# A change to a kernel

A Trainium2 kernel in raw Bass. Each change is traced through the code before it is run; then its result is given, and at the end why.

## The inputs

From the reference program:

~~~python
D_MODEL = 2048
BATCH = 1
SEQ = 1024
DEPTH = 1
CHUNK = 64
EPS = 1e-6
S5_WIDTH = D_MODEL // 2
S5_GROUP = 16
S5_GROUPS = S5_WIDTH // S5_GROUP
S5_STATE = 64
S5_DT_MIN = 1e-3
S5_DT_MAX = 1e-1
RET_HEADS = 8
RET_WIDTH = D_MODEL // 2
RET_V_HEAD = RET_WIDTH // RET_HEADS
RET_QK_HEAD = RET_V_HEAD // 2
RET_QK = RET_HEADS * RET_QK_HEAD
ROPE_BASE = 10000.0
COL_SIZES = (S5_WIDTH, S5_WIDTH, RET_QK, RET_QK, RET_WIDTH, RET_WIDTH, D_MODEL, D_MODEL)
IN_COLS = 2 * S5_WIDTH + 2 * RET_QK + 2 * RET_WIDTH + 2 * D_MODEL
SPLIT_IDX = (S5_WIDTH,
             2 * S5_WIDTH,
             2 * S5_WIDTH + RET_QK,
             2 * S5_WIDTH + 2 * RET_QK,
             2 * S5_WIDTH + 2 * RET_QK + RET_WIDTH,
             2 * S5_WIDTH + 2 * RET_QK + 2 * RET_WIDTH,
             2 * S5_WIDTH + 2 * RET_QK + 2 * RET_WIDTH + D_MODEL)
kernel_name = "hybrid_s5_retention_gated_block"
_drawn_inputs = setup_inputs
def setup_inputs(seed: int = 0) -> dict:
    key = jax.random.key(seed)
    ks = jax.random.split(key, 20)
    f32 = jnp.float32
    nrm = lambda k, s: jax.random.normal(k, s, f32)
    x = nrm(ks[0], (BATCH, SEQ, D_MODEL))
    norm_pre = 1.0 + 0.01 * nrm(ks[1], (DEPTH, D_MODEL))
    w_in = nrm(ks[2], (DEPTH, D_MODEL, IN_COLS)) * D_MODEL ** -0.5
    lam_re = -0.5 + 0.01 * nrm(ks[3], (DEPTH, S5_GROUPS, S5_STATE))
    lam_im = (math.pi * jnp.arange(S5_STATE, dtype=f32))[None, None, :] + 0.01 * nrm(ks[4], (DEPTH, S5_GROUPS, S5_STATE))
    log_step = jax.random.uniform(ks[5], (DEPTH, S5_GROUPS), f32, math.log(S5_DT_MIN), math.log(S5_DT_MAX))
    s5_b_re = nrm(ks[6], (DEPTH, S5_GROUPS, S5_STATE, S5_GROUP)) * (2 * S5_GROUP) ** -0.5
    s5_b_im = nrm(ks[7], (DEPTH, S5_GROUPS, S5_STATE, S5_GROUP)) * (2 * S5_GROUP) ** -0.5
    s5_c_re = nrm(ks[8], (DEPTH, S5_GROUPS, S5_GROUP, S5_STATE)) * (2 * S5_STATE) ** -0.5
    s5_c_im = nrm(ks[9], (DEPTH, S5_GROUPS, S5_GROUP, S5_STATE)) * (2 * S5_STATE) ** -0.5
    s5_d = nrm(ks[10], (DEPTH, S5_WIDTH))
    w_glu = nrm(ks[11], (DEPTH, S5_WIDTH, S5_WIDTH)) * S5_WIDTH ** -0.5
    b_glu = 0.01 * nrm(ks[12], (DEPTH, S5_WIDTH))
    w_proj_s5 = nrm(ks[13], (DEPTH, S5_WIDTH, D_MODEL)) * S5_WIDTH ** -0.5
    w_proj_ret = nrm(ks[14], (DEPTH, RET_WIDTH, D_MODEL)) * RET_WIDTH ** -0.5
    w_out = nrm(ks[15], (DEPTH, D_MODEL, D_MODEL)) * D_MODEL ** -0.5
    norm_post = 1.0 + 0.01 * nrm(ks[16], (DEPTH, D_MODEL))
    return {"x": x, "norm_pre": norm_pre, "w_in": w_in, "lam_re": lam_re, "lam_im": lam_im,
            "log_step": log_step, "s5_b_re": s5_b_re, "s5_b_im": s5_b_im, "s5_c_re": s5_c_re,
            "s5_c_im": s5_c_im, "s5_d": s5_d, "w_glu": w_glu, "b_glu": b_glu,
            "w_proj_s5": w_proj_s5, "w_proj_ret": w_proj_ret, "w_out": w_out, "norm_post": norm_post}
def setup_inputs(seed=0):
    import zlib
    import numpy as np
    out = dict(_drawn_inputs(seed))
    spreads = {}
    factors = {'norm_pre': 10.707,
     'lam_re': 64.0,
     'lam_im': 17.397,
     'log_step': 18.164,
     's5_b_re': 34.561,
     's5_b_im': 33.483,
     's5_c_re': 34.828,
     's5_c_im': 35.524,
     'b_glu': 28.37,
     'norm_post': 46.858}
    for name, (base, spread) in spreads.items():
        noise = np.random.default_rng([zlib.crc32(name.encode()), seed]).standard_normal(out[name].shape)
        drawn = base * np.exp(spread * noise) if base else spread * noise
        out[name] = __import__('jax').numpy.asarray(drawn.astype(out[name].dtype))
    for name, factor in factors.items():
        out[name] = (out[name] * factor).astype(out[name].dtype)
    return out
~~~

## The kernel

This version passes the check below. Parts that the changes do not touch are left out, as marked.

~~~python
import math
from contextlib import ExitStack
import numpy as np
import concourse.bass as bass
from concourse import mybir
F32 = mybir.dt.float32
F32R = mybir.dt.float32r
I32 = mybir.dt.int32
ALU = mybir.AluOpType
ACT = mybir.ActivationFunctionType
AX_X = mybir.AxisListType.X
P = 128
D_MODEL = 2048
# ... lines 14 to 17 left out
GROUP = 16
GROUPS = S5_WIDTH // GROUP
HEADS = 8
V_HEAD = S5_WIDTH // HEADS
QK_HEAD = V_HEAD // 2
ROPE_BASE = 10000.0
HALF = SEQ // 2
COLS = 512
STEP = 8
CHUNKS = SEQ // STEP
HC = CHUNKS // 2
BLOCK = 128
BLOCKS = SEQ // BLOCK
A11, S1, S2, S4, S3, A12, A22 = range(7)
NAMES = ("u", "v", "zr", "zs", "gs0", "gs1", "qk", "glu", "gr0", "gr1",
         "ws0", "ws1", "wr0", "wr1", "out0", "out1")
TILES = (8, 8, 8, 8, 8, 8, 8, 4, 8, 8, 4, 4, 4, 4, 8, 8)
BASE = tuple(7 * sum(TILES[:g]) for g in range(len(TILES) + 1))
# ... lines 36 to 38 left out
GU, GV, GZR, GZS, GGS0, GGS1, GQK, GGLU, GGR0, GGR1, GWS0, GWS1, GWR0, GWR1, GO0, GO1 = range(16)
ROWS_OUT = (GV, GO0, GO1)
OP_BASE = {GU: 0, GO0: 56, GGLU: 112, GWS0: 140, GWR0: 168}
A21_RET = 196
OPS = 200
RING = 3
A_RING = 4
# ... lines 46 to 49 left out
def place(s):
    g = max(i for i in range(len(TILES)) if BASE[i] <= s)
    p, k = divmod(s - BASE[g], TILES[g])
    return g, p, k
def step_of(g, p, k):
    return BASE[g] + p * TILES[g] + k
def ended(s):
# ... lines 57 to 59 left out
    return (g, p) if k == TILES[g] - 1 else None
def ops_of(g):
# ... lines 62 to 67 stand in the diff
def loads_until(g, k):
    return sum(t > k for t in TILES[:g + 1])
def build_program(nc, x, xT, wstream, gain_in, gain_out, b_glu, lam_re, lam_im, log_step,
                  b_ri, b_ir, c_ri, c_ir, d_rep, signs, eye, ones, dmat, zeta, xi,
                  gdec, rope, aops, spill, vrows, turned, m1d, m2d, m3d, out):
    with ExitStack() as ctx:
        def sb(name, shape, dt=F32):
            return ctx.enter_context(nc.sbuf_tensor(name, shape, dt))
        def sem(name):
            return ctx.enter_context(nc.semaphore(name))
        bx = sb("bx", [P, 8, COLS])
        by = sb("by", [P, 8, COLS])
        bz = sb("bz", [P, 8, COLS])
        araw = sb("araw", [P, A_RING, COLS])
        a_hi = sb("a_hi", [P, RING, COLS], F32R)
        a_lo = sb("a_lo", [P, RING, COLS], F32R)
        b_hi = sb("b_hi", [P, RING, COLS], F32R)
        b_lo = sb("b_lo", [P, RING, COLS], F32R)
        keep = sb("keep", [P, 4, 4 * COLS])
        work = sb("work", [P, 23200])
        eye_sb = sb("eye_sb", [P, P])
        ones_sb = sb("ones_sb", [P, P])
# ... lines 90 to 92 left out
        eps_sb = sb("eps_sb", [P, 1])
# ... lines 94 to 100 left out
        psum = ctx.enter_context(nc.psum_tensor("psum", [P, 8, COLS], F32))
        def area(a, n):
            return work[:, a:a + n]
        h_t = area(0, 16384).rearrange("p (i k n) -> p i k n", i=2, k=16)
        s_buf = area(16384, 4096).rearrange("p (k n) -> p k n", k=8)
        small = area(20544, 1024)
        (lam_r, lam_i, step_sb, par_re, par_im, d_sb, s0, s1, s2, s3, s4, s5, s6, s7, s8, s9) = [
            small[:, 64 * n:64 * n + 64] for n in range(16)]
        pow_re = area(21568, 576).rearrange("p (j g) -> p j g", j=9)
        pow_im = area(22144, 576).rearrange("p (j g) -> p j g", j=9)
        window = area(0, 8192).rearrange("p (g i h) -> p g i h", g=GROUPS, i=STEP)
        def by_gh(a):
            return area(a, 1024).rearrange("p (g h) -> p g h", g=GROUPS)
# ... lines 114 to 120 stand in the diff
        m3_tmp = area(18496, 1024).rearrange("p (g t h) -> p g t h", g=8, t=STEP)
# ... lines 122 to 148 left out
        m_t = area(0, 16384).rearrange("p (i k n) -> p i k n", i=2, k=16)
        gate = area(16384, 4096).rearrange("p (s n) -> p s n", s=2)
        def s_out(half):
            return area(20480, 2048) if half else area(16384, 2048)
        o_row = area(0, 16384).rearrange("p (i n) -> p i n", i=8)
        gain_row = area(16384, 2048)
# ... lines 155 to 164 stand in the diff
        a_loaded = [sem(f"a_loaded{r}") for r in range(A_RING)]
# ... lines 166 to 168 left out
        head, split, summed = sem("head"), sem("split"), sem("summed")
# ... lines 170 to 174 left out
        setup_step = sem("setup_step")
# ... lines 176 to 201 left out
        gated, merge_step, state_cleared = sem("gated"), sem("merge_step"), sem("state_cleared")
# ... lines 203 to 213 left out
        def by_step(a):
# ... lines 215 to 220 stand in the diff
        def side_banks(g):
# ... lines 222 to 232 left out
        def op_block(first, n=4):
            return aops[first:first + n].rearrange("k p m -> p k m")
# ... lines 235 to 239 left out
        def _(sp):
# ... lines 241 to 243 left out
            def load_x(q):
                i, first = q // 4, 4 * (q % 4)
                sp.dma_start(h_t[:, i, first:first + 4, :], xT[16 * i + first:16 * i + first + 4].rearrange("k p m -> p k m")
                             ).then_inc(x_loaded[q], 16)
            def load_b11(g, k):
                if g:
                    last = TILES[g - 1] - 1
                    sp.wait_ge(split, 2 * (step_of(g - 1, 6, min(k, last)) + 1))
                sp.dma_start(bx[:, k, :], weights(g, 0, 0, k)).then_inc(bx_loaded[k], 16)
# ... lines 253 to 257 left out
            def load_b22(g, k):
                if g:
                    last = TILES[g - 1] - 1
                    sp.wait_ge(split, 2 * (step_of(g - 1, 6, min(k, last)) + 1))
                sp.dma_start(bz[:, k, :], weights(g, 1, 1, k)).then_inc(bz_loaded[k], 16)
            def load_b21(g, k):
# ... lines 264 to 298 stand in the diff
                    dst = dst.rearrange("p (t c) -> p t c", t=STEP)
# ... lines 300 to 332 left out
            def load_qkv():
                for part, dst in ((0, q_t), (1, k_t)):
                    for a in range(4):
                        for par in range(2):
                            for two in range(2):
                                row = 32 * (2 * (a % 2) + par)
                                src = spill[4, :, 4 * part + 2 * two + a // 2, row:row + 32, :].rearrange("i p m -> p i m")
                                rows = slice(64 * par + 32 * two, 64 * par + 32 * two + 32)
                                sp.dma_start(dst[rows, a, :].rearrange("p (i m) -> p i m", i=2), src).then_inc(qkv_loaded, 16)
                sp.dma_start(v_row, vrows.rearrange("n p m -> p n m")).then_inc(qkv_loaded, 16)
                sp.dma_start(area(16384, 1024), dmat).then_inc(tables_loaded, 16)
                sp.dma_start(zeta_sb, zeta).then_inc(tables_loaded, 16)
# ... lines 345 to 367 stand in the diff
                        load_b21(g4, k4)
                    if p4 == 6 and g4 + 1 < len(TILES):
                        load_b11(g4 + 1, k4)
                        if k4 == TILES[g4] - 1:
                            for more in range(TILES[g4], TILES[g4 + 1]):
                                load_b11(g4 + 1, more)
                if p == 0:
# ... lines 375 to 444 left out
                over = ended(s - 10)
                if over and GWS0 <= over[0] <= GWR1 and over[1] >= 3:
# ... lines 447 to 455 stand in the diff
                    for n in range(2):
                        sp.dma_start(x_ring[:, n, :], x[n]).then_inc(rows_loaded[n], 16)
            sp.wait_ge(split, 2 * STEPS)
# ... lines 459 to 468 left out
        def _(pool):
# ... lines 470 to 477 stand in the diff
            for t in range(STEP - 1):
# ... lines 479 to 517 left out
            for n, op in enumerate((S1, S2, S4, S3)):
                pool.wait_ge(yr_summed, n + 1)
                src = s_ret[n] if n < 3 else y_r[:, 1, 0, :]
                pool.dma_start(op_block(OP_BASE[GWR0] + 4 * op), src.rearrange("p (k m) -> p k m", k=4)).then_inc(yr_ops_stored, 16)
            pool.wait_ge(yr_ops_stored, 4 * 16)
        @block.scalar
        def _(act):
# ... lines 525 to 550 stand in the diff
                    act.wait_ge(bz_loaded[k], 16 * (2 * loads_until(g, k) - 1))
# ... lines 552 to 555 left out
                src = by if p == 4 else bz if p in (3, 5) else bx
# ... lines 557 to 564 stand in the diff
                    act.wait_ge(g_stored[1], 4 * 16)
# ... lines 566 to 682 left out
            def retain():
                act.wait_ge(kept_stored[1], store_until(GGR0, 1))
                act.wait_ge(kept_stored[2], store_until(GGR0, 2))
                for n in range(BLOCKS):
# ... lines 687 to 692 left out
                    for par in range(2):
# ... lines 694 to 696 left out
                        A.activation(o_sq[:, par], o_t[n % 2][:, par], ACT.Square).then_inc(o_squared, 1)
                    for par in range(2):
                        act.wait_ge(osum_full, 2 * n + par + 1)
                        A.activation(o_sq[:, par], psum[:, 6 + par, :].rearrange("p (a n) -> p a n", a=4), ACT.Sqrt,
                                     scale=1.0 / V_HEAD, bias=eps_sb[:, 0:1]).then_inc(ostd_ready, 1)
                act.wait_ge(z_scaled, 16)
# ... lines 703 to 708 stand in the diff
                if over == (GV, 6):
# ... lines 710 to 734 left out
        def _(dve):
            V = nc.vector
            steps = [0]
            def then(ins):
                steps[0] += 1
                ins.then_inc(setup_step, 1)
                dve.wait_ge(setup_step, steps[0])
# ... lines 742 to 746 left out
            def tt(dst, a, b, op):
                then(V.tensor_tensor(dst, a, b, op))
# ... lines 749 to 757 left out
            def exp(dst, arg, n, r, bits):
                ts(r, arg, 89.0, ALU.min, -110.0, ALU.max)
                ts(n, r, 1.0 / math.log(2.0), ALU.mult)
                rint(n, n)
                then(V.scalar_tensor_tensor(r, n, -0.693359375, r, ALU.mult, ALU.add))
                then(V.scalar_tensor_tensor(r, n, 2.12194440e-4, r, ALU.mult, ALU.add))
                poly(dst, r, [1 / 5040, 1 / 720, 1 / 120, 1 / 24, 1 / 6, 0.5, 1.0, 1.0])
                ts(n, n, 127.0, ALU.add, 0.0, ALU.max)
                ts(n, n, 255.0, ALU.min, 8388608.0, ALU.mult)
# ... lines 767 to 778 stand in the diff
                then(V.scalar_tensor_tensor(s2, s1, -half_pi[0], s4, ALU.mult, ALU.add))
                for c in half_pi[1:]:
                    then(V.scalar_tensor_tensor(s2, s1, -c, s2, ALU.mult, ALU.add))
# ... lines 782 to 792 stand in the diff
                ts(s4, s3, -1.0, ALU.mult, 1.0, ALU.add)
                tt(s8, s6, s4, ALU.mult)
                tt(s9, s7, s3, ALU.mult)
                tt(s8, s8, s9, ALU.add)
# ... lines 797 to 802 stand in the diff
                ts(s3, s1, 1.0, ALU.is_equal)
                ts(s4, s1, 2.0, ALU.is_equal)
# ... lines 805 to 833 stand in the diff
                tt(s2, s2, s3, ALU.add)
                tt(par_re, s2, s1, ALU.mult)
                tt(s2, pow_im[:, 1, :], lam_r, ALU.mult)
# ... lines 837 to 842 stand in the diff
                        then(V.tensor_copy(scan_re[rows, r, :], pow_re[rows, 8, par::2]))
                        ts(scan_im[rows, r, :], pow_im[rows, 8, par::2], -1.0 if r else 1.0, ALU.mult)
            def by_group(a):
                return a.unsqueeze(2).broadcast_to([P, GROUPS, GROUP])
            def inputs_scaled(n):
                if n == 0:
                    dve.wait_ge(params_loaded, 4 * 16)
                    then(V.tensor_scalar(cc_p, cc_p, sign_sb[:, 0:1], None, ALU.mult))
                    then(V.tensor_scalar(bb_q, bb_q, sign_sb[:, 1:2], None, ALU.mult))
                elif n == 1:
                    tt(b_tmp, bb_p, by_group(par_im), ALU.mult)
                elif n == 2:
                    tt(bb_p, bb_p, by_group(par_re), ALU.mult)
                elif n == 3:
                    tt(b_tmp2, bb_q, by_group(par_im), ALU.mult)
                elif n == 4:
                    tt(bb_p, bb_p, b_tmp2, ALU.add)
                elif n == 5:
                    tt(bb_q, bb_q, by_group(par_re), ALU.mult)
                elif n == 6:
                    tt(bb_q, bb_q, b_tmp, ALU.subtract)
                else:
                    V.memset(zeros, 0.0).then_inc(zeros_ready, 1)
            def window_part(n):
                part, what = divmod(n, 3)
                gs = slice(8 * part, 8 * part + 8)
                def pows(a):
                    return a[:, 0:8, gs][:, ::-1, :].rearrange("p i g -> p g i").unsqueeze(3).broadcast_to([P, 8, STEP, GROUP])
                def coefs(a):
                    return a[:, gs, :].unsqueeze(2).broadcast_to([P, 8, STEP, GROUP])
                if what == 0:
                    tt(window[:, gs], coefs(bb_p), pows(pow_re), ALU.mult)
                elif what == 1:
                    tt(win_tmp, coefs(bb_q), pows(pow_im), ALU.mult)
                else:
                    V.tensor_tensor(window[:, gs], window[:, gs], win_tmp, ALU.add).then_inc(window_ready, 1)
                    dve.wait_ge(window_ready, part + 1)
            def m3_part(n):
# ... lines 881 to 887 left out
                if what == 0:
# ... lines 889 to 893 left out
                    V.tensor_tensor(stage, coefs(cc_p), pows(pow_re), ALU.mult).then_inc(m3_step, 1)
                elif what == 1:
                    if part:
                        dve.wait_ge(m3_ready, part)
                    V.tensor_tensor(m3_tmp, coefs(cc_q), pows(pow_im), ALU.mult).then_inc(m3_step, 1)
                else:
# ... lines 900 to 907 stand in the diff
                dve.wait_ge(rstd_ready, i + 1)
# ... lines 909 to 916 stand in the diff
# ... lines 917 to 919 left out
                if p == 1:
                    dve.wait_ge(by_loaded[k], 16 * loads_until(g, k))
                    dve.wait_ge(split, 2 * (step_of(g, 0, k) + 1))
# ... lines 923 to 930 left out
                else:
                    dve.wait_ge(bz_loaded[k], 16 * n)
                    dve.wait_ge(split, 2 * (step_of(g, 2, k) + 1))
                    V.tensor_tensor(bx[:, k, :], bz[:, k, :], bx[:, k, :], ALU.subtract).then_inc(summed, 1)
            def rests(s):
                g, p, k = place(s)
# ... lines 937 to 943 stand in the diff
                dve.wait_ge(step_done, step_of(g, p, TILES[g] - 1) + 1)
                b = KEEP[p]
# ... lines 946 to 974 stand in the diff
# ... lines 975 to 1115 left out
            def take_rows(g, p):
                b = KEEP[p]
                i = HALF_OF[b]
                col = COLS * (2 * (g - GO0) + COL_OF[b])
                if p == 6:
                    dve.wait_ge(act_evac, 4 * g + 4)
                else:
# ... lines 1123 to 1129 stand in the diff
            def sum_rows(i):
                dve.wait_ge(out_squared, (32 - 4) + 4 * i)
                V.tensor_reduce(rstd_out[:, 4 * i:4 * i + 4], ssq[:, 4 * i:4 * i + 4, :], AX_X, ALU.add).then_inc(out_sum, 1)
# ... lines 1133 to 1146 left out
            for s in range(STEPS + TAIL):
# ... lines 1148 to 1175 left out
                over = ended(s - 7)
                if over and over[0] == GQK and over[1] >= 3:
                    rotate(over[1])
                if over and over[0] == GGLU and over[1] >= 3:
                    finish_glu(over[1])
# ... lines 1181 to 1221 stand in the diff
                if g == GQK:
# ... lines 1223 to 1254 left out
                            finish_row(n)
# ... lines 1256 to 1268 stand in the diff
                elif p == 1:
                    if g:
                        pe.wait_ge(act_evac, 4 * g)
                    else:
                        pe.wait_ge(std_ready, 2)
# ... lines 1274 to 1412 left out
            for s in range(STEPS):
# ... lines 1414 to 1418 left out
                    outputs()
# ... lines 1420 to 1425 stand in the diff
    scale = QK_HEAD ** -0.5
# ... lines 1427 to 1449 left out
    at = np.cumsum([0, S5_WIDTH, S5_WIDTH, 512, 512, S5_WIDTH, S5_WIDTH, D_MODEL, D_MODEL])
# ... lines 1451 to 1490 left out
def kernel(**inputs):
# ... lines 1492 to 1496 left out
    args["aops"] = nc.dram_tensor("aops", (OPS, P, COLS), F32, kind="Internal").ap()
    args["spill"] = nc.dram_tensor("spill", (7, 2, 8, P, COLS), F32, kind="Internal").ap()
# ... lines 1499 to 1507 left out
~~~

## The check

Each version is built for the chip and then run in the instruction-level simulator with its race detector on. The run must end, and the outputs must be finite and agree with the reference within bounds. A version can fail by a data race, a semaphore race, a deadlock, NaN or inf, wrong values, a read of memory that it has not written, or a refusal by the build. The simulator fills memory that was never written with NaN and refuses most reads of bytes that still belong to an earlier tile.

## Change 1, to the kernel above

~~~diff
--- before.py
+++ after.py
@@ -62,6 +62,15 @@
     if g < GGLU or g in (GGR0, GGR1):
         return OP_BASE[GU]
     return OP_BASE[{GGLU: GGLU, GWS0: GWS0, GWS1: GWS0, GWR0: GWR0, GWR1: GWR0, GO0: GO0, GO1: GO0}[g]]
+def h_order(i, k):
+    if i == 0:
+        return k if k < 8 else 16 + k
+    return 8 + 2 * (k % 8) + k // 8
+def s_order(g, p, k):
+    order = {S1: 0, S2: 1, S4: 2, S3: 3}[p]
+    return 8 * order + k + 1 if g == GU else 32 + 2 * order + k // 4 + 1
+def a_loads(s):
+    return (s - 7 * 8 * (1 if s < BASE[GO0] else 2)) // A_RING + 1
 def sums_before(g, p, k):
     order = {1: 0, 2: 1, 4: 2, 6: 3}
     return 4 * sum(TILES[:g]) + order[p] * TILES[g] + k
@@ -114,7 +123,7 @@
         bb_p, bb_q, b_tmp, b_tmp2, cc_p, cc_q = [by_gh(8192 + 1024 * n) for n in range(6)]
         zeros = area(10240, 1024)
         win_tmp = area(14336, 1024).rearrange("p (g i h) -> p g i h", g=8, i=STEP)
-        powers_tmp = area(14336, 1024).rearrange("p (n g) -> p n g", n=16)
+        powers_tmp = keep[:, 3, 1024:2048].rearrange("p (n g) -> p n g", n=16)
         lags = area(15360, 1024)
         m2_stage = area(16448, 4096).rearrange("p (s n) -> p s n", s=8)
         m3_stage = [area(16448 + 1024 * n, 1024).rearrange("p (g t h) -> p g t h", g=8, t=STEP) for n in range(2)]
@@ -155,10 +164,12 @@
         x_ring = area(18432, 4096).rearrange("p (s n) -> p s n", s=2)
         x_late = [by[:, 0:4, :], by[:, 4:8, :], bz[:, 0:4, :], bz[:, 4:8, :]]
         sq_ring = keep[:, 0:2, :]
-        rstd = keep[:, 2, 0:1024].rearrange("p (i n) -> p i n", i=2)
+        rstd = keep[:, 3, 0:1024].rearrange("p (i n) -> p i n", i=2)
         consts_loaded, rates_loaded, params_loaded = sem("consts_loaded"), sem("rates_loaded"), sem("params_loaded")
         x_loaded = [sem(f"x_loaded{q}") for q in range(8)]
-        squared, sums_done = sem("squared"), sem("sums_done")
+        squared, folded, sums_done = sem("squared"), sem("folded"), sem("sums_done")
+        powers_ready = sem("powers_ready")
+        s_kept = [sem(f"s_kept{n}") for n in range(2)]
         eps_ready, std_ready, rstd_ready = sem("eps_ready"), sem("std_ready"), sem("rstd_ready")
         h_ready, s_ready = sem("h_ready"), sem("s_ready")
         op_stored = [sem(f"op_stored{p}") for p in range(7)]
@@ -215,6 +226,20 @@
             return a.rearrange("p (n t c) -> p n t c", n=4, t=STEP)
         def token_as_step(a):
             return a.rearrange("p n (c t) -> p n t c", t=STEP)
+        def left(s):
+            g, p, k = place(s)
+            if g not in (GU, GO0):
+                return araw[:, s % A_RING, :]
+            whole = m_t if g == GO0 else h_t
+            if p == A11:
+                return whole[:, 0, k, :]
+            if p == A12:
+                return whole[:, 0, 8 + k, :]
+            if p == A22:
+                return whole[:, 1, 8 + k, :]
+            if p == S3:
+                return whole[:, 1, k, :]
+            return s_out(k // 4)[:, COLS * (k % 4):COLS * (k % 4) + COLS] if g == GO0 else s_buf[:, k, :]
         def main_banks(g):
             a = 4 * (g % 2)
             return psum[:, a:a + 4, :]
@@ -264,35 +289,37 @@
                 sp.wait_ge(split, 2 * (step_of(g, 4, k) + 1))
                 sp.dma_start(bz[:, k, :], weights(g, 1, 0, k)).then_inc(bz_loaded[k], 16)
             def store_ops(g, p):
-                last = g == GO0
                 for n in range(2):
                     ks = slice(4 * n, 4 * n + 4)
-                    src = h_t if not last else m_t
+                    whole = m_t if g == GO0 else h_t
                     if p in (A11, A12, A22):
                         i, first = (1, 8) if p == A22 else (0, 8 if p == A12 else 0)
-                        if not last:
-                            sp.wait_ge(h_ready, 16 * i + first + 4 * n + 4)
+                        src = whole[:, i, first + 4 * n:first + 4 * n + 4, :]
+                        if g == GU:
+                            sp.wait_ge(h_ready, h_order(i, first + 4 * n + 3) + 1)
                         else:
                             sp.wait_ge(gated, {A11: 11, A12: 15, A22: 16}[p])
-                        sp.dma_start(op_block(OP_BASE[g] + 8 * p + 4 * n), src[:, i, first + 4 * n:first + 4 * n + 4, :]
-                                     ).then_inc(op_stored[p], 16)
                     else:
-                        order = {S1: 0, S3: 1, S2: 2, S4: 3}[p]
-                        sp.wait_ge(s_ready, (8 if last else 0) + 2 * order + n + 1)
-                        if p == S3:
-                            src = src[:, 1, ks, :]
-                        elif last:
-                            src = s_out(n).rearrange("p (k m) -> p k m", k=4)
-                        else:
-                            src = s_buf[:, ks, :]
-                        sp.dma_start(op_block(OP_BASE[g] + 8 * p + 4 * n), src).then_inc(op_stored[p], 16)
+                        src = whole[:, 1, ks, :]
+                        if p != S3:
+                            src = s_out(n).rearrange("p (k m) -> p k m", k=4) if g == GO0 else s_buf[:, ks, :]
+                        sp.wait_ge(s_ready, s_order(g, p, 4 * n + 3))
+                    done = s_kept[n] if p in (S1, S2) else op_stored[p]
+                    sp.dma_start(op_block(OP_BASE[g] + 8 * p + 4 * n), src).then_inc(done, 16)
+            def ops_kept(g, p):
+                uses = 2 if g == GO0 else 1
+                if p in (S1, S2):
+                    for n in range(2):
+                        sp.wait_ge(s_kept[n], 32 * uses - (16 if p == S1 else 0))
+                else:
+                    sp.wait_ge(op_stored[p], 32 * uses)
             def load_a(s):
                 g, p, k = place(s)
                 if s >= A_RING:
                     sp.wait_ge(split, 2 * (s - A_RING + 1))
                 dst = araw[:, s % A_RING, :]
-                if g in (GU, GO0):
-                    sp.wait_ge(op_stored[p], 64 if g == GO0 else 32)
+                if g in (GV, GO1) and k == 0:
+                    ops_kept(g - 1, p)
                 if g == GGLU and p in (A11, A12, A22):
                     i, j = (1, 4 + k) if p == A22 else (0, 4 + k if p == A12 else k)
                     src = turned[8 + j].rearrange("(t q c) -> q t c", t=STEP, q=P)[:, :, HC * i:HC * i + HC]
@@ -345,23 +372,30 @@
                 sp.dma_start(xi_sb, xi).then_inc(tables_loaded, 16)
             for q in range(4):
                 load_x(q)
-            for k in range(4):
-                load_b11(0, k)
-            for q in range(4, 8):
-                load_x(q)
-            for k in range(4, 8):
-                load_b11(0, k)
+            for q in range(4):
+                load_b11(0, 2 * q)
+                load_b11(0, 2 * q + 1)
+                load_x(4 + q)
             for s in range(STEPS):
                 g, p, k = place(s)
                 at = s - BASE[g]
-                if g == GU and k == 0:
-                    store_ops(g, p)
-                if g == GO0 and k == 0 and p < 4:
-                    store_ops(g, p)
-                if g == GO0 and at == 12:
-                    for later in (A12, A22, S3):
-                        store_ops(g, later)
-                load_a(s)
+                if g in (GU, GO0):
+                    if at == 16:
+                        store_ops(g, S1)
+                    if at == 18:
+                        store_ops(g, A11)
+                    if at == 20:
+                        store_ops(g, A22)
+                    if at == 24:
+                        store_ops(g, S2)
+                    if at == 32:
+                        store_ops(g, S4)
+                    if at == 36:
+                        store_ops(g, A12)
+                    if at == 40:
+                        store_ops(g, S3)
+                else:
+                    load_a(s)
                 if s >= A_RING:
                     g4, p4, k4 = place(s - A_RING)
                     if p4 == 4:
@@ -447,9 +481,8 @@
                     n = 4 * (over[0] - GWS0) + over[1] - 3 + 2
                     if n < 16:
                         load_gate(n)
-                if g == GO0 and at == 36:
-                    for p2 in (S1, S2, S4):
-                        sp.wait_ge(op_stored[p2], 64)
+                if g == GO0 and at == 44:
+                    sp.wait_ge(op_stored[S4], 64)
                     sp.dma_start(gain_row, gain_out).then_inc(gain_row_loaded, 16)
                 if g == GO1 and at == 8:
                     sp.wait_ge(op_stored[S4], 64)
@@ -470,8 +503,9 @@
             for dst, src in ((ones_sb[:, :], ones), (eye_sb[:, :], eye), (gain_sb[:, :], gain_in),
                              (bglu_sb[:, :], b_glu), (gdec_sb[:, :], gdec)):
                 pool.dma_start(dst, src).then_inc(consts_loaded, 16)
-            for p in range(7):
+            for p in (A11, S4, S3, A12, A22):
                 pool.wait_ge(op_stored[p], 32)
+            pool.wait_ge(split, 2 * BASE[GV])
             for dst, src in ((bb_p, b_ri), (bb_q, b_ir), (cc_p, c_ri), (cc_q, c_ir)):
                 pool.dma_start(dst.rearrange("p g h -> p (g h)"), src).then_inc(params_loaded, 16)
             pool.wait_ge(zeros_ready, 1)
@@ -525,26 +559,41 @@
             A = nc.scalar
             for dst, src in ((lam_r, lam_re), (lam_i, lam_im), (step_sb, log_step), (sign_sb[:, :], signs), (d_sb, d_rep)):
                 act.dma_start(dst, src).then_inc(rates_loaded, 16)
-            act.wait_ge(eps_ready, 1)
-            for q in range(8):
+            def square(q):
                 act.wait_ge(x_loaded[q], 16)
                 if q >= 2:
                     act.wait_ge(sums_done, q - 1)
                 i, first = q // 4, 4 * (q % 4)
                 A.activation(sq_ring[:, q % 2, :], h_t[:, i, first:first + 4, :].rearrange("p k m -> p (k m)"), ACT.Square
                              ).then_inc(squared, 1)
-                if q == 4:
-                    act.wait_ge(sums_done, 4)
-                    A.activation(rstd[:, 0, :], psum[:, 4, :], ACT.Sqrt, scale=1.0 / D_MODEL, bias=eps_sb[:, 0:1]).then_inc(std_ready, 1)
-            act.wait_ge(sums_done, 8)
-            A.activation(rstd[:, 1, :], psum[:, 5, :], ACT.Sqrt, scale=1.0 / D_MODEL, bias=eps_sb[:, 0:1]).then_inc(std_ready, 1)
+            def root(i):
+                act.wait_ge(sums_done, 4 * i + 4)
+                A.activation(rstd[:, i, :], psum[:, 4 + i, :], ACT.Sqrt, scale=1.0 / D_MODEL, bias=eps_sb[:, 0:1]).then_inc(std_ready, 1)
+            act.wait_ge(eps_ready, 1)
+            A.activation(rstd[:, 1, 0:1], eps_sb[:, 0:1], ACT.Sqrt)
+            for q in range(4):
+                square(q)
+            root(0)
+            square(4)
+            square(5)
             def heads(s):
                 g, p, k = place(s)
                 r = s % RING
-                act.wait_ge(a_loaded[s % A_RING], 16 * (s // A_RING + 1))
+                if g == GU:
+                    if p in (A11, A12, A22):
+                        act.wait_ge(h_ready, h_order(p == A22, k if p == A11 else 8 + k) + 1)
+                    else:
+                        act.wait_ge(s_ready, s_order(g, p, k))
+                elif g == GO0:
+                    if p in (A11, A12, A22):
+                        act.wait_ge(gated, {A11: 11, A12: 15, A22: 16}[p])
+                    else:
+                        act.wait_ge(s_ready, s_order(g, p, k))
+                else:
+                    act.wait_ge(a_loaded[s % A_RING], 16 * a_loads(s))
                 if s >= RING:
                     act.wait_ge(step_done, s - RING + 1)
-                A.activation(a_hi[:, r, :], araw[:, s % A_RING, :], ACT.Copy).then_inc(head, 1)
+                A.activation(a_hi[:, r, :], left(s), ACT.Copy).then_inc(head, 1)
                 if p == 0:
                     act.wait_ge(bx_loaded[k], 16 * loads_until(g, k))
                 elif p == 3:
@@ -557,8 +606,11 @@
                 A.activation(b_hi[:, r, :], src[:, k, :], ACT.Copy).then_inc(head, 1)
             def free(b, g):
                 if g == 0:
-                    act.wait_ge(sums_done, 8)
-                    act.wait_ge(h_ready, 32)
+                    if b < 2:
+                        act.wait_ge(sums_done, 8)
+                    if b == 3:
+                        act.wait_ge(h_ready, 32)
+                        act.wait_ge(powers_ready, 1)
                     return
                 if g == GQK and b == 1:
                     act.wait_ge(g_stored[0], 4 * 16)
@@ -703,6 +755,12 @@
             for s in range(STEPS + TAIL):
                 if s < STEPS:
                     heads(s)
+                if s == 0:
+                    square(6)
+                if s == 1:
+                    square(7)
+                if s == 2:
+                    root(1)
                 over = ended(s - 3)
                 if over and over[1] in (0, 1, 2, 6):
                     evacuate(*over)
@@ -767,12 +825,10 @@
                 then(V.tensor_copy(bits.bitcast(I32), n))
                 tt(dst, dst, bits, ALU.mult)
             def magnitudes():
-                dve.wait_ge(rates_loaded, 5 * 16)
-                exp(s0, step_sb, s1, s2, s3)
                 tt(s4, lam_r, s0, ALU.mult)
                 exp(par_re, s4, s1, s2, s3)
                 tt(s4, lam_i, s0, ALU.mult)
-            def angles():
+            def quarter_turns():
                 ts(s1, s4, 2.0 / math.pi, ALU.mult)
                 rint(s1, s1)
                 half_pi = [1.5703125, 4.8351287841796875e-4, -3.1385570764541626e-7, 6.077100506506192e-11]
@@ -782,11 +838,13 @@
                 ts(s3, s1, 0.25, ALU.mult, -0.375, ALU.add)
                 rint(s3, s3)
                 then(V.scalar_tensor_tensor(s1, s3, -4.0, s1, ALU.mult, ALU.add))
+            def sines():
                 tt(s5, s2, s2, ALU.mult)
                 poly(s6, s5, [2.7557319e-6, -1.98412698e-4, 8.33333333e-3, -1.66666667e-1, 1.0])
                 tt(s6, s6, s2, ALU.mult)
+            def cosines():
                 poly(s7, s5, [2.48015873e-5, -1.38888889e-3, 4.16666667e-2, -0.5, 1.0])
-            def quadrants():
+            def swap_quadrants():
                 ts(s3, s1, 1.0, ALU.is_equal)
                 ts(s4, s1, 3.0, ALU.is_equal)
                 tt(s3, s3, s4, ALU.add)
@@ -797,6 +855,7 @@
                 tt(s7, s7, s4, ALU.mult)
                 tt(s6, s6, s3, ALU.mult)
                 tt(s7, s7, s6, ALU.add)
+            def sign_quadrants():
                 ts(s3, s1, 2.0, ALU.is_ge, -2.0, ALU.mult)
                 ts(s3, s3, 1.0, ALU.add)
                 tt(s8, s8, s3, ALU.mult)
@@ -805,29 +864,32 @@
                 tt(s3, s3, s4, ALU.add)
                 ts(s3, s3, -2.0, ALU.mult, 1.0, ALU.add)
                 tt(s7, s7, s3, ALU.mult)
-            def powers():
+            def first_powers():
+                dve.wait_ge(h_ready, 32)
                 then(V.memset(pow_re[:, 0, :], 1.0))
                 then(V.memset(pow_im[:, 0, :], 0.0))
                 tt(pow_im[:, 1, :], par_re, s8, ALU.mult)
                 tt(pow_re[:, 1, :], par_re, s7, ALU.mult)
-                for m in (1, 2, 4):
-                    re_m = pow_re[:, m:m + 1, :].broadcast_to([P, m, GROUPS])
-                    im_m = pow_im[:, m:m + 1, :].broadcast_to([P, m, GROUPS])
-                    p_rr, p_ii, p_ri, p_ir = [powers_tmp[:, 4 * n:4 * n + m, :] for n in range(4)]
-                    V.tensor_tensor(p_rr, pow_re[:, 1:1 + m, :], re_m, ALU.mult).then_inc(setup_step, 1)
-                    V.tensor_tensor(p_ii, pow_im[:, 1:1 + m, :], im_m, ALU.mult).then_inc(setup_step, 1)
-                    V.tensor_tensor(p_ri, pow_re[:, 1:1 + m, :], im_m, ALU.mult).then_inc(setup_step, 1)
-                    V.tensor_tensor(p_ir, pow_im[:, 1:1 + m, :], re_m, ALU.mult).then_inc(setup_step, 1)
-                    steps[0] += 4
-                    dve.wait_ge(setup_step, steps[0])
-                    V.tensor_tensor(pow_re[:, m + 1:2 * m + 1, :], p_rr, p_ii, ALU.subtract).then_inc(setup_step, 1)
-                    steps[0] += 1
-                    tt(pow_im[:, m + 1:2 * m + 1, :], p_ri, p_ir, ALU.add)
-            def factors():
+            def more_powers(m):
+                re_m = pow_re[:, m:m + 1, :].broadcast_to([P, m, GROUPS])
+                im_m = pow_im[:, m:m + 1, :].broadcast_to([P, m, GROUPS])
+                p_rr, p_ii, p_ri, p_ir = [powers_tmp[:, 4 * n:4 * n + m, :] for n in range(4)]
+                V.tensor_tensor(p_rr, pow_re[:, 1:1 + m, :], re_m, ALU.mult).then_inc(setup_step, 1)
+                V.tensor_tensor(p_ii, pow_im[:, 1:1 + m, :], im_m, ALU.mult).then_inc(setup_step, 1)
+                V.tensor_tensor(p_ri, pow_re[:, 1:1 + m, :], im_m, ALU.mult).then_inc(setup_step, 1)
+                V.tensor_tensor(p_ir, pow_im[:, 1:1 + m, :], re_m, ALU.mult).then_inc(setup_step, 1)
+                steps[0] += 4
+                dve.wait_ge(setup_step, steps[0])
+                V.tensor_tensor(pow_re[:, m + 1:2 * m + 1, :], p_rr, p_ii, ALU.subtract).then_inc(setup_step, 1)
+                steps[0] += 1
+                tt(pow_im[:, m + 1:2 * m + 1, :], p_ri, p_ir, ALU.add)
+            def inverse_rates():
                 tt(s1, lam_r, lam_r, ALU.mult)
                 tt(s2, lam_i, lam_i, ALU.mult)
                 tt(s1, s1, s2, ALU.add)
-                then(V.reciprocal(s1, s1))
+                V.reciprocal(s1, s1).then_inc(powers_ready, 1)
+                dve.wait_ge(powers_ready, 1)
+            def factors():
                 ts(s0, pow_re[:, 1, :], -1.0, ALU.add)
                 tt(s2, s0, lam_r, ALU.mult)
                 tt(s3, pow_im[:, 1, :], lam_i, ALU.mult)
@@ -837,6 +899,7 @@
                 tt(s3, s0, lam_i, ALU.mult)
                 tt(s2, s2, s3, ALU.subtract)
                 tt(par_im, s2, s1, ALU.mult)
+            def scan_factors():
                 for par in range(2):
                     rows = slice(64 * par, 64 * par + 64)
                     for r in range(2):
@@ -900,8 +963,16 @@
                     dve.wait_ge(m3_step, 2 * part + 2)
                     V.tensor_tensor(stage, stage, m3_tmp, ALU.subtract).then_inc(m3_ready, 1)
             V.memset(eps_sb[:, :], EPS).then_inc(eps_ready, 1)
-            magnitudes()
+            dve.wait_ge(rates_loaded, 5 * 16)
+            exp(s0, step_sb, s1, s2, s3)
             dve.wait_ge(consts_loaded, 5 * 16)
+            def fold(q):
+                dve.wait_ge(squared, q + 1)
+                V.tensor_tensor(sq_ring[:, q % 2, 0:1024], sq_ring[:, q % 2, 0:1024], sq_ring[:, q % 2, 1024:2048], ALU.add
+                                ).then_inc(folded, 1)
+                dve.wait_ge(folded, 2 * q + 1)
+                V.tensor_tensor(sq_ring[:, q % 2, 0:512], sq_ring[:, q % 2, 0:512], sq_ring[:, q % 2, 512:1024], ALU.add
+                                ).then_inc(folded, 1)
             def invert(i):
                 dve.wait_ge(std_ready, i + 1)
                 V.reciprocal(rstd[:, i, :], rstd[:, i, :]).then_inc(rstd_ready, 1)
@@ -909,8 +980,10 @@
             def scale_h(i, k):
                 V.scalar_tensor_tensor(h_t[:, i, k, :], h_t[:, i, k, :], gain_sb[:, k:k + 1], rstd[:, i, :],
                                        ALU.mult, ALU.mult).then_inc(h_ready, 1)
+            for q in range(4):
+                fold(q)
             invert(0)
-            for k in range(16):
+            for k in range(8):
                 scale_h(0, k)
             def weights_summed(s):
                 g, p, k = place(s)
@@ -937,7 +1010,7 @@
                 r = s % RING
                 src = by if p == 4 else bz if p in (3, 5) else bx
                 dve.wait_ge(head, 2 * s + 1)
-                V.tensor_tensor(a_lo[:, r, :], araw[:, s % A_RING, :], a_hi[:, r, :].bitcast(F32), ALU.subtract).then_inc(split, 1)
+                V.tensor_tensor(a_lo[:, r, :], left(s), a_hi[:, r, :].bitcast(F32), ALU.subtract).then_inc(split, 1)
                 dve.wait_ge(head, 2 * s + 2)
                 V.tensor_tensor(b_lo[:, r, :], src[:, k, :], b_hi[:, r, :].bitcast(F32), ALU.subtract).then_inc(split, 1)
             def evacuate(g, p):
@@ -946,29 +1019,37 @@
                 dve.wait_ge(act_evac, 4 * g + {3: 3, 4: 2, 5: 1}[p])
                 banks = main_banks(g) if p == 4 else side_banks(g)
                 V.tensor_tensor(kept_view(g, b), bank_view(g, banks), kept_view(g, b), ALU.add).then_inc(dve_evac, 1)
-            def left_sums(g, a, at):
-                last = g == GO0
-                for n in range(2):
-                    ks = slice(4 * n, 4 * n + 4)
-                    k2 = slice(8 + 4 * n, 12 + 4 * n)
-                    s_n = s_out(n).rearrange("p (k m) -> p k m", k=4) if last else s_buf[:, ks, :]
-                    done = 8 if last else 0
-                    stores = 64 if last else 32
-                    if at == 5 + n:
-                        if last:
-                            dve.wait_ge(gated, 16)
-                        else:
-                            dve.wait_ge(h_ready, 32)
-                        V.tensor_tensor(s_n, a[:, 1, ks, :], a[:, 1, k2, :], ALU.add).then_inc(s_ready, 1)
-                    if at == 7 + n:
-                        dve.wait_ge(s_ready, done + n + 1)
-                        V.tensor_tensor(a[:, 1, ks, :], a[:, 0, ks, :], a[:, 1, ks, :], ALU.subtract).then_inc(s_ready, 1)
-                    if at == 11 + n:
-                        dve.wait_ge(op_stored[S1], stores)
-                        V.tensor_tensor(s_n, s_n, a[:, 0, ks, :], ALU.subtract).then_inc(s_ready, 1)
-                    if at == 18 + n:
-                        dve.wait_ge(op_stored[S2], stores)
-                        V.tensor_tensor(s_n, a[:, 0, k2, :], s_n, ALU.subtract).then_inc(s_ready, 1)
+            def sum_h(p, k):
+                a11, a12, a21, a22 = h_t[:, 0, k, :], h_t[:, 0, 8 + k, :], h_t[:, 1, k, :], h_t[:, 1, 8 + k, :]
+                if p == S1:
+                    dve.wait_ge(h_ready, h_order(1, 8 + k) + 1)
+                    V.tensor_tensor(s_buf[:, k, :], a21, a22, ALU.add).then_inc(s_ready, 1)
+                elif p == S2:
+                    dve.wait_ge(s_kept[k // 4], 16)
+                    V.tensor_tensor(s_buf[:, k, :], s_buf[:, k, :], a11, ALU.subtract).then_inc(s_ready, 1)
+                elif p == S4:
+                    dve.wait_ge(s_kept[k // 4], 32)
+                    dve.wait_ge(h_ready, h_order(0, 8 + k) + 1)
+                    V.tensor_tensor(s_buf[:, k, :], a12, s_buf[:, k, :], ALU.subtract).then_inc(s_ready, 1)
+                else:
+                    dve.wait_ge(s_ready, k + 1)
+                    V.tensor_tensor(a21, a11, a21, ALU.subtract).then_inc(s_ready, 1)
+            def sum_m(p, n):
+                ks = slice(4 * n, 4 * n + 4)
+                k2 = slice(8 + 4 * n, 12 + 4 * n)
+                s_n = s_out(n).rearrange("p (k m) -> p k m", k=4)
+                if p == S1:
+                    dve.wait_ge(gated, 16)
+                    V.tensor_tensor(s_n, m_t[:, 1, ks, :], m_t[:, 1, k2, :], ALU.add).then_inc(s_ready, 1)
+                elif p == S2:
+                    dve.wait_ge(s_kept[n], 48)
+                    V.tensor_tensor(s_n, s_n, m_t[:, 0, ks, :], ALU.subtract).then_inc(s_ready, 1)
+                elif p == S4:
+                    dve.wait_ge(s_kept[n], 64)
+                    V.tensor_tensor(s_n, m_t[:, 0, k2, :], s_n, ALU.subtract).then_inc(s_ready, 1)
+                else:
+                    dve.wait_ge(s_ready, s_order(GO0, S1, 4 * n))
+                    V.tensor_tensor(m_t[:, 1, ks, :], m_t[:, 0, ks, :], m_t[:, 1, ks, :], ALU.subtract).then_inc(s_ready, 1)
             def take_lags():
                 dve.wait_ge(lags_full, 1)
                 V.tensor_tensor(lags, lags, psum[:, 0:2, :].rearrange("p b n -> p (b n)"), ALU.add).then_inc(lags_ready, 1)
@@ -1123,7 +1204,7 @@
                     dve.wait_ge(dve_evac, 3 * g + p - 2)
                 if g == GO0 and p == 3:
                     dve.wait_ge(gain_row_loaded, 16)
-                    for op in range(7):
+                    for op in (A11, S4, S3, A12, A22):
                         dve.wait_ge(op_stored[op], 64)
                 V.tensor_tensor(o_row[:, 4 * i:4 * i + 4, col:col + COLS], kept_4(b),
                                 gain_row[:, col:col + COLS].unsqueeze(1).broadcast_to([P, 4, COLS]), ALU.mult).then_inc(gained, 1)
@@ -1181,41 +1262,72 @@
                 over = ended(s - 5)
                 if over and GWS0 <= over[0] <= GWR1 and over[1] >= 3:
                     merge(*over)
-                if over and over[0] >= GO0 and over[1] >= 3:
+                if over and over[0] == GO1 and over[1] >= 3:
                     take_rows(*over)
+                if g == GO1 and 1 <= at < 5:
+                    take_rows(GO0, at + 2)
                 if g == GU:
+                    if at == 3:
+                        invert(1)
+                    if 4 <= at < 12:
+                        scale_h(1, at - 4)
+                        scale_h(1, at + 4)
+                        sum_h(S1, at - 4)
+                    if 14 <= at < 22:
+                        sum_h(S2, at - 14)
+                    if 22 <= at < 30:
+                        scale_h(0, at - 14)
+                        sum_h(S4, at - 22)
+                    if 30 <= at < 38:
+                        sum_h(S3, at - 30)
+                    if at == 38:
+                        magnitudes()
+                    if at == 42:
+                        quarter_turns()
+                    if at == 44:
+                        sines()
+                    if at == 46:
+                        cosines()
+                    if at == 48:
+                        swap_quadrants()
+                    if at == 50:
+                        sign_quadrants()
+                    if at == 52:
+                        first_powers()
+                        more_powers(1)
+                    if at == 54:
+                        more_powers(2)
+                if g == GO0:
+                    if at in (5, 6):
+                        sum_m(S1, at - 5)
+                    if at in (14, 18):
+                        sum_m(S2, (at - 14) // 4)
+                    if at in (22, 26):
+                        sum_m(S4, (at - 22) // 4)
+                    if at in (28, 30):
+                        sum_m(S3, (at - 28) // 2)
+                if g == GV:
                     if at == 0:
-                        invert(1)
-                    if 1 <= at <= 4:
-                        for n in range(4 * at - 4, 4 * at):
-                            scale_h(1, n)
-                    left_sums(GU, h_t, at)
-                if g == GO0:
-                    left_sums(GO0, m_t, at)
-                if g == GV:
+                        more_powers(4)
                     if at == 2:
-                        angles()
+                        inverse_rates()
                     if at == 4:
-                        quadrants()
+                        factors()
                     if at == 6:
-                        for op in range(7):
-                            dve.wait_ge(op_stored[op], 32)
-                        powers()
-                    if at == 8:
-                        factors()
-                    if 9 <= at < 17:
-                        inputs_scaled(at - 9)
-                    if 20 <= at < 44:
-                        window_part(at - 20)
-                    if at == 45:
+                        scan_factors()
+                    if 8 <= at < 16:
+                        inputs_scaled(at - 8)
+                    if 17 <= at < 53 and (at - 17) % 3 < 2:
+                        window_part((at - 17) // 3 * 2 + (at - 17) % 3)
+                    if at == 55:
                         dve.wait_ge(consts_loaded, 5 * 16)
                         tt(lags.rearrange("p (j h g) -> p j h g", j=8, h=GROUP),
                            eye_sb[:, P - GROUP:P].unsqueeze(1).unsqueeze(3).broadcast_to([P, 8, GROUP, 8]),
                            d_sb.rearrange("p (j g) -> p j g", j=8).unsqueeze(2).broadcast_to([P, 8, GROUP, 8]), ALU.mult)
                 if g == GZR:
-                    if 4 <= at < 28:
-                        m3_part(at - 4)
-                    if at == 30:
+                    if 4 <= at < 40 and (at - 4) % 3 < 2:
+                        m3_part((at - 4) // 3 * 2 + (at - 4) % 3)
+                    if at == 41:
                         dve.wait_ge(m1_stored, 15 * 16)
                         V.memset(state[:, 0], 0.0).then_inc(scan_done, 1)
                         V.memset(ret_state[:, :, :], 0.0).then_inc(state_cleared, 1)
@@ -1256,13 +1368,19 @@
         @block.tensor
         def _(pe):
             T = nc.tensor
+            def sum_squares(q):
+                if q < 4:
+                    pe.wait_ge(folded, 2 * q + 2)
+                    T.matmul(psum[:, 4, :], ones_sb[:, :], sq_ring[:, q % 2, 0:COLS], start=(q == 0), stop=(q == 3)).then_inc(sums_done, 1)
+                else:
+                    pe.wait_ge(squared, q + 1)
+                    for n in range(4):
+                        done = T.matmul(psum[:, 5, :], ones_sb[:, :], sq_ring[:, q % 2, COLS * n:COLS * n + COLS],
+                                        start=(q == 4 and n == 0), stop=(q == 7 and n == 3))
+                    done.then_inc(sums_done, 1)
             pe.wait_ge(consts_loaded, 5 * 16)
-            for q in range(8):
-                pe.wait_ge(squared, q + 1)
-                for n in range(4):
-                    done = T.matmul(psum[:, 4 + q // 4, :], ones_sb[:, :], sq_ring[:, q % 2, COLS * n:COLS * n + COLS],
-                                    start=(q % 4 == 0 and n == 0), stop=(q % 4 == 3 and n == 3))
-                done.then_inc(sums_done, 1)
+            for q in range(6):
+                sum_squares(q)
             def banks_free(g, p):
                 if p == 0 and g:
                     pe.wait_ge(dve_evac, 3 * g)
@@ -1420,6 +1538,8 @@
                 if s == BASE[GGR1]:
                     retain()
                 multiply(s)
+                if s in (0, 1):
+                    sum_squares(6 + s)
 def retention_tables():
     log_g = np.log1p(-np.exp2(-5.0 - np.arange(HEADS)))
     idx = np.arange(BLOCK)
~~~

### Trace

1. The hunks, in order.
- New helpers `h_order`, `s_order`, `a_loads`.
- `powers_tmp` moves to `keep[:, 3, 1024:2048]`, `rstd` to `keep[:, 3, 0:1024]`. New semaphores `folded`, `powers_ready`, `s_kept[0..1]`.
- `left(s)`: GU and GO0 read operands from `h_t`/`m_t`/`s_buf`/`s_out`, not `araw`.
- SP: `store_ops` rewritten, `ops_kept` new, stores moved to `at` 16 to 40, no `load_a` for GU and GO0, `gain_row` load at `at == 44`.
- Pool: waits on five `op_stored` and `split >= 2*BASE[GV]`.
- ACT: `square`, `root`, a dummy Sqrt into `rstd[:, 1, 0:1]`, new waits in `heads` and `free`.
- DVE: setup functions cut up, `fold`, `sum_h`, `sum_m`, `take_rows(GO0)` delayed, new schedule.
- PE: `sum_squares`, q = 6, 7 after `multiply(0)`, `multiply(1)`.

2. Do the counters match the increments? `h_ready` order: `scale_h(0, 0..7)` gives indices 0 to 7; at 4 to 11 give pairs 8+2j and 9+2j, equal to `h_order(1, j)` and `h_order(1, 8+j)`; at 22 to 29 give `scale_h(0, 8..15)`, indices 24 to 31 = 16+k. `s_ready`: S1 1 to 8, S2 9 to 16, S4 17 to 24, S3 25 to 32, then `sum_m` 33 to 40, as `s_order` says. `a_loads`: BASE[GV] = 56 gives 1. BASE[GO0] = 7*92 = 644; s = 643 gives 587//4+1 = 147; s = 700 gives 588//4+1 = 148. Slot 0 had loads at 56 to 640, 147 of them, so 148 follows. GO0 holds exactly 56 steps.

3. Can SP and DVE wait on each other? `sum_h(S2, 0)` at 14 waits `s_kept[0] >= 16`; the store is at SP step 16. Before it, in GU, SP waits for no step's `split`. The DVE order of `rests` against the extras, and the p = 1 to 3 loads, lie in lines left out. From the printed lines SP needs only `s_ready >= 8` (DVE at 11), before 14. S2 is stored at SP 24, needing DVE at 21; its reader is at 22. SP at 20 waits `h_ready >= 24`, met at 11. `heads(8)` needs `s_ready 1` (at 4), `heads(16)` needs 9 (at 14), `heads(32)` needs 17 (at 22), `heads(40)` needs `h_ready 25` (at 22). No printed cycle.

4. Is `s_kept` ambiguous? One DMA per n is in flight: the S2 store waits `s_ready` 12 or 16, whose producers waited `s_kept >= 16`. For GO0 the values are 48 and 64, and `ops_kept` gives 16/32 and 48/64. `op_stored[p]` is waited only at the full 32 or 64, so the rule of the Trainium skill page "DMA: Bandwidth & Descriptors", that only the full count shows landed data, is kept.

5. Overwrites of `s_buf[:, k]`. `sum_h(S2, k)` at 14+k overwrites S1 after `rests(8+k)`, which waited `head` for ACT's read. The DVE's own read in `rests(8+k)` is not waited directly, but `rests(8+k+3)` waits `head`, whose producer waited `step_done` of step 8+k, and the PE there consumed `a_lo`. The distance is 6 steps, so the chain holds. S4 at 22+k against step 16+k is the same. The SP read is covered by `s_kept`. The read of S1 by `sum_h(S2)` follows through SP's `s_ready` wait.

6. `sum_h(S3, k)` overwrites `a21` after `s_ready >= k+1`, the S1 reader; A22 is the other half of `h_t[:, 1]`. `sum_m` at 14 overwrites the block read by steps 8 to 11, distance 3 from step 11: `rests(14)` waits `head` of step 14, whose copy waited `step_done >= BASE+12`. This closes if `rests(s)` precedes the extras; that loop head is left out. At 18, 22 and 26 the distance is again 3.

7. The dummy activation. `A.activation(rstd[:, 1, 0:1], eps_sb[:, 0:1], ACT.Sqrt)` has no `then_inc`. The next write of those bytes is `root(1)` on the same engine. With no increment on the dummy, no semaphore names its completion directly. Later ACT instructions do increment: `square(0)` raises `squared`, and `root(1)` waits `sums_done >= 8`, which descends from `squared`. The Trainium skill page "PSUM — Partial Sum Buffer" calls the ScalarE queue strict FIFO; it does not state completion order. It is a write over a write, with eight activations and a cross-engine chain between. Possible for a strict detector, not shown. The read of `eps_sb` follows `eps_ready`.

8. `fold(q)`: waits `squared >= q+1`, then `folded >= 2q+1`; PE waits 2q+2; `square(q+2)` waits `sums_done >= q+1`. Sum of four 512-column blocks is preserved. `square(6)` waits `sums_done 5` (q = 4), `square(7)` waits 6; `sum_squares(6)` after `multiply(0)` needs `squared 7`, issued after `heads(0)`. Bank 5 stays open while p = 0 of g = 0 writes `main_banks(0)`, banks 0 to 3; p = 1 waits `std_ready 2`. `root(0)` reads bank 4, and `sum_squares` from q = 4 on writes bank 5: different banks.

9. `keep[:, 3]`. `free(3, 0)` waits `h_ready 32` and `powers_ready`, raised at GV at 2. `KEEP` is left out. `evacuate` on ACT covers p = 0, 1, 2, 6 as counts 1 to 4; DVE p = 3, 4, 5 wait 3, 2, 1, so three buffers pair with p = 2, 1, 0, and p = 6 is the fourth, evacuated at s = 55+3 = 58, GV at 2. `rstd` formerly sat in buffer 2 and moves to the one consistent with last use. ACT issues `heads(58)` first, so DVE passes `rests(58)` and reaches `inverse_rates`. `more_powers(4)` ends in `tt`, waited before the reciprocal; `powers_tmp` is dead then. `free(2, 0)` has no wait and buffer 2 now has no earlier user.

10. Setup values. `s0` is written first and read at 38; `s4` passes to `quarter_turns`; `s1` survives `sines`, `cosines` until `sign_quadrants`; `inverse_rates` rewrites it later. `small` (20544 up) and `pow_*` (to 22720) lie beyond `s_buf` (16384 to 20480). `window_part` indices: at 17, 18 give 0, 1; at 51 gives 22, at 52 offset 35 has remainder 2 and is skipped; offset 33, 34 are at 50, 51, giving 22, 23. The figure for at 51 is therefore 23, and all 24 parts run. `m3_part` likewise covers 0 to 23. `window` writes over `h_t` after `params_loaded`, behind pool's `op_stored` and `split >= 112` waits.

11. GO0 tail. `gain_row` (16384 to 18432) overlaps `s_out(0)`, read by steps 32 to 35; SP at 44 has waited `op_stored[S4] 64`, and `split` of step 39 through `load_b21`. `take_rows(GO0, 3..6)` writes `o_row` over `m_t` at GO1 at 1 to 4, after `rests` of step 55 and the five `op_stored 64` waits. The `dve_evac`/`act_evac 4g+4` waits: p = 6 evacuates at GO1 at 2, before at 4. ACT's first GO1 evacuation is at 10, after these reads; its `gained` wait is left out, and the order 3, 4, 5, 6 of increments is unchanged.

12. Weighing. Counts agree, no printed cycle, no new space. The riskiest accesses are `sum_m(S2)` at distance 3, closed by `act.wait_ge(step_done, s - RING + 1)` together with `dve.wait_ge(head, 2 * s + 1)`, and the unsignalled dummy Sqrt before `root(1)`, separated by the `sums_done` chain. No fault is certain; a data race ranks first among possible ones. The forecast is a pass.

Verdict before the run: it passes the check (chance of passing: 60 in 100).

### Result

The version failed with a data race.

~~~text
RaceCondition: Single-core race (core 0)
READ(bx) without proper synchronization with prior op WRITE(bx) that updates bx_loaded4 to 192, but this READ only waited on bx_loaded4 >= 176. The prior op is SDMA packets on HWDGE queue of SP (qSPDynamicHW) engines 0,1,2,3,4,5,6,7,8,9,10,11,12,13,14,15 (#1103 on engine 0).
Prior Instruction I-2208 :  SP DMACopy wait:S[split]>=1288 out=[dt.float32@bx_set+2048:[[4096, 128], [1, 512]]] in=[dt.float32@in_wstream_set+24379392:[[512, 128], [1, 512]]] queue=qSPDynamicHW mode=Copy oob_is_err=True cce_op=AluOpType.bypass single_packet=False ant_dge_precooked=True  update:S[bx_loaded4]+=16
Current Instruction I-6546 : ACT Activation wait:S[bx_loaded4]>=160 out=[dt.float32r@b_hi_set:[[1536, 128], [1, 512]]] in=[dt.float32@bx_set+2048:[[4096, 128], [1, 512]], 0, 1, 0] func=ActivationFunctionType.Copy  update:S[head]++1
~~~

## Trying a fix

The message sets GO0's B11 load of `bx[:, 4, :]` (`split` >= 1288 = 2*644) against ACT's copy of it. That load brings `bx_loaded4` to 192, but the copy names 160. `loads_until(GO0, 4)` counts the ten groups with `TILES` above 4. SP issues twelve: at p4 == 6, `load_b11(g4 + 1, k4)` runs for every k4 of the old group, so GQK to GGLU and GGR1 to GWS0 (8 tiles to 4) also load k = 4 to 7. The 176 is the count after the second surplus load. Before the change, `heads` waited for `a_loaded` from a later SP load, which likely covered the early count; the new GO0 branch in `heads` drops it. A repair can make loads and counts agree. Skipping surplus loads does so for k = 4 to 7, and for GGR0, GGR1 and GO1, whose waits are short too; raising waits would keep useless loads.

~~~diff
--- before.py
+++ after.py
@@ -402,5 +402,6 @@
                         load_b21(g4, k4)
                     if p4 == 6 and g4 + 1 < len(TILES):
-                        load_b11(g4 + 1, k4)
+                        if k4 < TILES[g4 + 1]:
+                            load_b11(g4 + 1, k4)
                         if k4 == TILES[g4] - 1:
                             for more in range(TILES[g4], TILES[g4 + 1]):
~~~

GO0's load of k = 4 now brings `bx_loaded4` to 160, the value the copy waits for; GO1's brings 176. The skipped tiles have no reader in GGLU or GWS0, and `load_a(s)` there already makes SP wait for the same `split` count, so no ordering is lost. The remaining risk is a similar shortfall in the `by` or `bz` loads in lines left out, or in the GO0 sums and row stores, which the first message could have hidden. Chance of passing: 70 in 100.

The patched version passed the check.

The patched version passes: `bx_loaded4` now reaches 160 with GO0's own load, and neither the `by` and `bz` waits nor the GO0 sums and row stores, which the forecast left open, failed. It was not run on a chip. The patch cures the fault and gives up no part of the change, only loads into `bx[:, 4:8, :]` that nothing read. That `a_loaded` hid the miscount before rests partly on left-out lines.

## Why change 1 failed

The rule, from the message and the Trainium skill page "DMA: Bandwidth & Descriptors": a read of what an SP DMA loads must be ordered after the full completion of that DMA, by a wait for the count that this DMA brings or by another wait that implies it. Before the change `heads(648)` also waited for `load_a(648)`, issued on SP after the B11 load. By that page an increment lands after every earlier write of its SDMA engine, and both loads span 128 partitions, so that likely covered the read.

On a chip no printed line orders the pair in the failing version, so stale weights can reach `b_hi` (not run).

The trace in hindsight. No step visited `bx_loaded`. Step 1 noted "no `load_a` for GU and GO0", and among the load counts step 2 recounted only `a_loads`. Step 12's "Counts agree" is false for `bx_loaded[4]`, and the forecast rested on it. It was assumed that `act.wait_ge(bx_loaded[k], 16 * loads_until(g, k))` stood alone; `TILES`, `loads_until` and the unconditional `load_b11(g4 + 1, k4)` were all printed.

Other false figures, none decisive:
- Step 3, "`heads(32)` needs 17 (at 22)": S4 is p = 3, so `heads(24)` needs 17; `heads(32)` needs 25 (at 30).
- Step 11, "read by steps 32 to 35": S4 reads `s_out(0)` at 24 to 27.
- Step 7, "eight activations": fifteen printed ones lie between.

The dummy Sqrt that step 12 ranked as a risk remains in the patched version, which passed; that pass settles nothing about the chip.

To carry over. When a change removes a DMA and the consumer's wait on it, recount the consumer's remaining DMA waits against every increment actually issued, especially where groups differ in tile count: the removed wait may have covered an earlier DMA whose own wait value was too low.
